# A change to a kernel

A Trainium2 kernel in Tile. Each change is traced through the code before it is run; then its result is given, and at the end why.

## The inputs

From the reference program:

~~~python
D_MODEL = 1024
BATCH = 1
SEQ = 1024
DEPTH = 2
DEC_BATCH = 8
DEC_SEQ = 8
PAST_LEN = 256
PAGE_SIZE = 128
N_A_LAYERS = DEPTH // 2
N_B_LAYERS = DEPTH - N_A_LAYERS
SSM_GROUP = 16
N_GROUPS = D_MODEL // SSM_GROUP
SSM_STATE = 64
SSM_CHUNK = 128
DT_MIN = 1e-3
DT_MAX = 1e-1
N_HEADS = 8
HEAD_DIM = 64
V_DIM = 2 * HEAD_DIM
QK_WIDTH = N_HEADS * 2 * HEAD_DIM
V_WIDTH = N_HEADS * V_DIM
D_FF = 2816
CONV_W = 3
Q_BLOCK = 128
NORM_EPS = 1e-6
kernel_name = 'yoco_s5_diffattn_convffn_step'
~~~

The reference program's inputs, by name, type and shape:

~~~text
x_prompt: float32 [1, 1024, 1024]
x_sample: float32 [8, 8, 1024]
state_ssm_re: float32 [1, 8, 64, 64]
state_ssm_im: float32 [1, 8, 64, 64]
state_conv: float32 [2, 8, 2, 5632]
cache_k: float32 [20, 128, 8, 128]
cache_v: float32 [20, 128, 8, 128]
page_table: int32 [8, 2]
a_pre_g: float32 [1, 1024]
a_post_g: float32 [1, 1024]
ssm_lam_re: float32 [1, 64, 64]
ssm_lam_im: float32 [1, 64, 64]
ssm_log_dt: float32 [1, 64]
ssm_b_re: float32 [1, 64, 64, 16]
ssm_b_im: float32 [1, 64, 64, 16]
ssm_c_re: float32 [1, 64, 16, 64]
ssm_c_im: float32 [1, 64, 16, 64]
ssm_d: float32 [1, 1024]
glu_w: float32 [1, 1024, 2048]
kv_norm_g: float32 [1024]
w_k: float32 [1024, 1024]
w_v: float32 [1024, 1024]
b_pre_g: float32 [1, 1024]
b_post_g: float32 [1, 1024]
w_q: float32 [1, 1024, 1024]
lam_q1: float32 [1, 64]
lam_k1: float32 [1, 64]
lam_q2: float32 [1, 64]
lam_k2: float32 [1, 64]
sub_g: float32 [1, 128]
w_o: float32 [1, 1024, 1024]
f_pre_g: float32 [2, 1024]
f_post_g: float32 [2, 1024]
w_up: float32 [2, 1024, 5632]
conv_w: float32 [2, 3, 5632]
conv_b: float32 [2, 5632]
w_down: float32 [2, 2816, 1024]
~~~

## The kernel

This version passes the check below. Parts that the changes do not touch are left out, as marked.

~~~python
import math
from contextlib import ExitStack
import concourse.bass as bass
import concourse.tile as tile
from concourse import mybir
from concourse.bass import ds, ts
from concourse.masks import make_identity
from concourse._compat import with_exitstack
F32 = mybir.dt.float32
BF16 = mybir.dt.bfloat16
F32R = mybir.dt.float32r
I32 = mybir.dt.int32
AF = mybir.ActivationFunctionType
ALU = mybir.AluOpType
AX = mybir.AxisListType
PSUM = bass.MemoryType.PSUM
DRAM = bass.MemoryType.DRAM
P = 128
D = 1024
KT = D // P
SEQ = 1024
NB = 8
NQ = 8
TS = NB * NQ
T = SEQ + TS
NTT = SEQ // P
G = 64
C = 16
S = 64
L = 8
NCH = SEQ // L
NU = NCH + NB
FF = 2816
F2 = 2 * FF
NF = FF // P
NH = 8
HD = 64
VD = 128
PAST = 256
EPS = 1e-6
LAM_INIT = 0.8 - 0.6 * math.exp(-0.3 * 1)
MAGIC = 12582912.0
RSQ_MAGIC = float(0x5F3759DF - (1 << 22) - (1 << 30))
TWO_PI = 6.283185
HALF_PI = 1.5707963
TG = SEQ + 10 * NB
def bc(ap, axis, n):
    a = ap.unsqueeze(axis)
    shp = list(a.shape)
    shp[axis] = n
    return a.broadcast_to(shp)
def consts():
    import numpy as np
    r = np.arange(P)
    h, j, q = r // 16, (r // 8) % 2, r % 8
    rows = np.stack([8.0 * 2.0 ** -(h + 1.0), q, j == 0, j == 1], axis=1).astype(np.float32)
    sel = ((h * NQ + q)[:, None] == np.arange(NH * NQ)[None, :]).astype(np.float32)
    return {"c_rows": rows, "c_sel": sel}
@with_exitstack
def trunk_kernel(ctx, tc, I, O):
    nc = tc.nc
    V = nc.vector
    A = nc.scalar
    PE = nc.tensor
    GP = nc.gpsimd
    uid = [0]
    def nm(s):
        uid[0] += 1
        return f"{s}_{uid[0]}"
    cpool = ctx.enter_context(tc.tile_pool(name="cpool", bufs=1))
    pspool = ctx.enter_context(tc.tile_pool(name="pspool", bufs=1, space=PSUM))
    dpool = ctx.enter_context(tc.tile_pool(name="dpool", bufs=1, space=DRAM))
    xpool = ctx.enter_context(tc.tile_pool(name="xpool", bufs=1, side="right"))
    def psum(tag="mm"):
        return pspool.tile([P, 512], F32, tag=tag, name=nm(tag), bufs=5 if tag == "mm" else 3)
    def psum_t():
        return psum("tr")
    def ctile(shape, tag, dtype=F32):
        return cpool.tile(shape, dtype, tag=tag, name=tag)
# ... lines 80 to 83 left out
    x1d = dpool.tile([T, D], F32, tag="x1d", name="x1d")
    zsd = dpool.tile([24, 96, P], F32, tag="zsd", name="zsd")
    def flat(t, n=512):
        return t[:, 0:n]
    def rstd_from(pool, ss, n, parts, tag, n_mean=D, bufs=None, pre=None, aside=False):
        kw = {"bufs": bufs} if bufs else {}
        v = pool.tile([P, n], F32, tag=tag + "v", name=nm("rv"), **kw)
        s = pool.tile([P, n], F32, tag=tag + "s", name=nm("rs"), **kw)
        r = pool.tile([P, n], F32, tag=tag + "r", name=nm("rr"), **kw)
# ... lines 93 to 110 left out
    xh = xpool.tile([P, KT, T], F32R, tag="xT_hi", name="xT_hi")
    xl = xpool.tile([P, KT, T], F32R, tag="xT_lo", name="xT_lo")
    def split_evac(hi_ap, lo_ap, ps_ap, scale=None):
        if scale is None:
            A.copy(hi_ap, ps_ap)
            V.tensor_tensor(lo_ap, ps_ap, hi_ap.bitcast(F32), ALU.subtract)
        else:
            A.mul(hi_ap, ps_ap, scale)
            V.scalar_tensor_tensor(lo_ap, ps_ap, scale, hi_ap.bitcast(F32), op0=ALU.mult, op1=ALU.subtract)
    def pexp(pool, out, x, shape, tag):
        def pt(shp, t, dtype=F32):
            return pool.tile(shp, dtype, tag=t, name=nm(t))
# ... lines 123 to 128 left out
        V.tensor_scalar(n, xc, 1.4426950408889634, MAGIC, op0=ALU.mult, op1=ALU.add)
        V.tensor_scalar(n, n, MAGIC, None, op0=ALU.subtract)
# ... lines 131 to 135 left out
        V.tensor_scalar(p2, n, 127.0, 8388608.0, op0=ALU.add, op1=ALU.mult)
        V.scalar_tensor_tensor(out, q, 1.0, p2.bitcast(F32), op0=ALU.add, op1=ALU.mult)
    def s5(then):
        with ExitStack() as c5:
            c5l = ExitStack()
            small = c5.enter_context(tc.tile_pool(name="s5small", bufs=1, side="right"))
            keep = c5l.enter_context(tc.tile_pool(name="s5keep", bufs=1))
            def kt_(shape, tag):
                return (keep if tag in ("Dt", "Yt") else small).tile(shape, F32, tag=tag, name=tag)
            xp = I["x_prompt"][0].rearrange("(k j) d -> k j d", j=L)
            xq = I["x_sample"]
            xsd = dpool.tile([TS, D], F32, tag="xsd", name="xsd")
            def smp(w):
                gw = P // NB * C
                return xsd[:, w * gw : (w + 1) * gw].rearrange("(b j) (g c) -> g b j c", j=L, c=C)
# ... lines 151 to 157 left out
            PH = kt_([P, 4, 8], "PH")
# ... lines 159 to 165 left out
            with tc.tile_pool(name="s5prep", bufs=1, reuse_waits="tile") as pr:
                def pt(shape, tag, dtype=F32):
                    return pr.tile(shape, dtype, tag=tag, name=tag)
# ... lines 169 to 183 left out
                xj = [pr.tile([P, D], F32, tag="xj", name=nm("xj"), bufs=4) for _ in range(4)]
# ... lines 185 to 195 left out
                for j in range(L):
                    if j >= 4:
                        xj.append(pr.tile([P, D], F32, tag="xj", name=nm("xj"), bufs=4))
# ... lines 199 to 250 left out
                R = pt([G, 10, S], "R")
# ... lines 252 to 288 left out
                NT = pt([G, 4, L, 2, S], "NT")
# ... lines 290 to 308 left out
                EX = pt([G, 4, 2, S], "EX")
# ... lines 310 to 366 left out
            bp = c5l.enter_context(tc.tile_pool(name="s5blk", bufs=2, reuse_waits="tile"))
            up = c5l.enter_context(tc.tile_pool(name="s5unit", bufs=2, reuse_waits="tile"))
            BG = 8
            NBK = G // BG
            NE = NCH + 1
# ... lines 372 to 374 left out
            def bt_(tag, bufs=None):
                return bp.tile([P, BG, P], F32, tag=tag, name=nm(tag), **({"bufs": bufs} if bufs else {}))
            M1s = [bt_(f"M1{i}", 1) for i in range(2)]
            Rs = [up.tile([P, 3, NE], F32, tag=f"R{i}", name=f"R{i}", bufs=1) for i in range(3)]
# ... lines 379 to 410 left out
            def load(b):
                zk = bp.tile([P, L, P], F32, tag="zk", name=nm("zk"), bufs=3)
                nc.sync.dma_start(zk, xp[:, :, b * P : (b + 1) * P])
                blocks[b] = [zk]
            def scale(b):
                xg = bt_("xg")
                zk = blocks[b][0]
                blocks[b].append(xg)
                for j in range(L):
                    A.mul(v4(xg)[:, :, j], zk[:, j].rearrange("p (g c) -> p g c", c=C), rs[:, j : j + 1])
                    if j % 4 == 3:
                        yield
            def tables(b):
                gs = slice(b * BG, (b + 1) * BG)
                def tb(w):
                    return Dt[:, w, :, gs].rearrange("p j g -> p g j").unsqueeze(3).broadcast_to([P, BG, L, C])
                def yb(w):
                    return Yt[:, w, gs].unsqueeze(2).broadcast_to([P, BG, L, C])
# ... lines 429 to 444 left out
            def lags(b):
# ... lines 446 to 455 left out
                dd = bp.tile([C, BG, C], F32, tag="dd", name=nm("dd"), bufs=1)
# ... lines 457 to 461 left out
            def ut(tag, w=P, bufs=2):
                return up.tile([P, 3, w], F32, tag=tag, name=nm(tag), bufs=bufs)
# ... lines 464 to 483 left out
            def states(k):
                b, u0, nu = units[k]
                U, M2, za = live[k]
                ps, pw = psum(), psum()
                for i in range(nu):
                    PE.matmul(ps[:, i * NU : (i + 1) * NU], M2[:, i, 0:P], U[:, i], start=True, stop=True)
                for i in range(nu):
                    PE.matmul(pw[:, i * P : (i + 1) * P], M2[:, i, 64 : 64 + P], U[:, i, NB:NU], start=True, stop=True)
                live[k] = U, za, ps, pw
            def factors(k):
                g0, nu = units[k][0] * BG + units[k][1], units[k][2]
                A.copy(Rs[k % 3][:, 0:nu, 1:NCH], bc(r8[:, g0 : g0 + nu], 2, NCH - 1))
            def scan(k):
                b, u0, nu = units[k]
                U, za, ps, pw = live[k]
                R = Rs[k % 3]
# ... lines 500 to 510 left out
                E = ut("E", NE)
# ... lines 512 to 517 left out
            def out(k):
                b, u0, nu = units[k]
                zk, xg, gn, cl, cw = blocks[b]
                M1 = M1s[b % 2]
                U, cE, sE = live.pop(k)
                g0 = b * BG + u0
                ps = psum()
# ... lines 525 to 537 left out
            def gelu(k):
                b, u0, nu = units[k]
                zk, ps = blocks[b][0], live.pop(k)
                A.activation(zk[:, :, u0 * C : (u0 + nu) * C].rearrange("p t (u c) -> p u t c", c=C),
                             ps[:, 0 : nu * P].rearrange("p (u t c) -> p u t c", t=L, c=C),
                             AF.Gelu_apprx_tanh)
                zs = up.tile([P, P], F32, tag="zs", name=nm("zs"))
                A.activation(zs[0 : 32 * nu], ps[0 : 32 * nu, 3 * P : 4 * P], AF.Gelu_apprx_tanh)
                nc.sync.dma_start(zsd[k, 0 : 32 * nu], zs[0 : 32 * nu])
            def z_out(b):
                zk = blocks.pop(b)[0]
                pz = [psum_t(), psum()]
                for jh in range(2):
# ... lines 551 to 563 left out
            with tc.manual_schedule():
                def run(*gs):
                    for g in gs:
                        next(g, None)
# ... lines 568 to 579 left out
                for k in range(-1, nun):
                    b, i = k // 3, k % 3
                    if k + 2 < nun:
                        turn(k + 2)
                    zo = z_out(b - 1) if i == b % 2 and b > 0 else iter(())
                    run(zo)
                    if k >= 0:
                        out(k)
                    if i == 1 and b + 1 < NBK:
                        lag = lags(b + 1)
                        run(lag)
# ... lines 591 to 597 left out
                    if k + 2 < nun:
                        factors(k + 2)
                    if i == b % 2 and b > 0 and b + 2 < NBK:
                        load(b + 2)
                    if i == 1 and b + 1 < NBK:
                        run(lag)
                        if b + 2 < NBK:
                            tab = tables(b + 2)
                            run(tab)
                            if b % 2 == 0:
                                ang = angles(b // 2 + 1)
                                run(ang)
                    if i == 2 and b + 2 < NBK:
                        sca = scale(b + 2)
                        run(sca, tab)
                        if b % 2 == 0:
                            run(ang)
                    if i == 0 and b + 1 < NBK:
                        run(sca, tab)
                for _ in z_out(NBK - 1):
# ... lines 618 to 625 left out
            wim = ps[0:G, S:P]
            q = slice(0, G)
            V.tensor_tensor(fs[:, 0], wre, lf[q, 0], ALU.mult)
            V.tensor_tensor(ft[:, 0], wim, lf[q, 1], ALU.mult)
# ... lines 630 to 651 left out
    wstack = ExitStack()
    pools = {}
    ORDER = [NTT] + list(range(NTT))
    ORDER_U = [0, 3, 1, 4, 2, 5, 6, NTT, 7]
    ORDER_O = [NTT, 0, 3, 1, 4, 2, 5, 6, 7]
    EARLY, LATE = ORDER_O[:5], ORDER_O[5:]
    def open_w():
        pools["w"] = wstack.enter_context(tc.tile_pool(name="wpool", bufs=1, reuse_waits="tile"))
    def open_dense():
        if "w" not in pools:
            open_w()
        pools["ph"] = wstack.enter_context(tc.tile_pool(name="phase", bufs=1, reuse_waits="tile"))
    def close_dense():
        wstack.close()
        pools.clear()
    NWX = 11
    def wslot(name, dtype=F32):
        c = pools["wc"] = (pools.get("wc", -1) + 1) % NWX
        return pools["w"].tile([P, 1024], dtype, tag=f"wx{c}", name=nm(name), bufs=1)
    def load_w(parts, gains=None):
        wp = pools["w"]
        raw = wp.tile([P, 1024], F32, tag="raw", name=nm("raw"), bufs=2)
        hi, lo = wslot("whi", F32R), wslot("wlo", F32R)
        for view, src in parts:
            nc.sync.dma_start(view(raw), src)
        if gains is not None:
            n = gains.shape[1]
            rv = raw.rearrange("p (n w) -> p n w", n=n)
            GP.tensor_tensor(rv, rv, bc(gains, 2, 1024 // n), ALU.mult)
        A.copy(hi, raw)
        V.tensor_tensor(lo, raw, hi.bitcast(F32), ALU.subtract)
        return hi, lo
    NACC, NGR = 14, 5
    def slot(tag, shape=None, dtype=F32):
        al = {"gx": "acc", "post": "acc", "junk": "gr"}
        shp, bufs = {"acc": ([P, 2 + SEQ + NB * 10], NACC), "gx": ([P, 4, 2 * P], NACC), "gr": ([P, 512], NGR),
                     "xr": ([P, D], 2), "junk": ([P, D], NGR), "post": ([P, D], NACC),
                     "cvo": ([P, 4, 18], 2), "cpar": ([P, 2 * NF, 20], 1), "ss": ([P, 1], 4)}[tag]
        tag = al.get(tag, tag)
        return pools["ph"].tile(shape or shp, dtype, tag=tag, name=nm(tag), bufs=bufs)
    def mm3(out, lh, ll, rh, rl, start, stop, skip=False):
        kw = {"skip_group_check": True} if skip else {}
        PE.matmul(out, lh, rh, start=start, stop=False, **kw)
        PE.matmul(out, lh, rl, start=False, stop=False, **kw)
        PE.matmul(out, ll, rh, start=False, stop=stop, **kw)
    def tokens(tt):
        return (tt * P, P) if tt < NTT else (SEQ, TS)
    def row_bcast(src):
        t = slot("post")
        nc.sync.dma_start(t, src.partition_broadcast(P))
        return t
    def square_sum(y, n):
        junk = slot("junk", dtype=BF16)
        ss = slot("ss")
        A.activation(junk[0:n, 0 : y.shape[1]], y, AF.Square, accum_out=ss[0:n])
        return ss[0:n]
    sums = {}
    def part(y, tt, post, cs):
        n = tokens(tt)[1]
        ss = square_sum(y, n)
        if tt in sums:
            p = sums[tt]
            V.scalar_tensor_tensor(p, ss, -0.5 / D, p, op0=ALU.mult, op1=ALU.add)
        else:
            p = sums[tt] = pools["ph"].tile([P, 1], F32, tag=f"pre{tt}", name=nm("pre"), bufs=1)[0:n]
            V.tensor_scalar(p, ss, -0.5 / D, -0.5 * EPS, op0=ALU.mult, op1=ALU.add)
        V.tensor_tensor(y, y, post[0:n, cs], ALU.mult)
    def tail_a(y, tt, post, xsrc, xdst, last=False, rest=slice(0, D), aside=False):
        t0, n = tokens(tt)
        xr = slot("xr")
        nc.sync.dma_start(xr[0:n], xsrc(tt))
        halves = (slice(512, D), slice(0, 512)) if last else (slice(0, D),)
        ss = square_sum(y[:, rest], n)
        for hs in halves if last else (rest,):
            V.tensor_tensor(y[:, hs], y[:, hs], post[0:n, hs], ALU.mult)
        r = rstd_from(pools["ph"], ss, 1, n, "n1", bufs=4, pre=sums.pop(tt, None), aside=aside)
        for hs in halves:
            V.scalar_tensor_tensor(y[:, hs], y[:, hs], r[0:n], xr[0:n, hs], op0=ALU.mult, op1=ALU.add)
            nc.sync.dma_start(xdst(tt)[:, hs], y[:, hs])
    def tail_n(y, tt, aside, gain=None):
        n = tokens(tt)[1]
        r = rstd_from(pools["ph"], square_sum(y, n), 1, n, "n1", bufs=4, aside=aside)
        if gain is None:
            A.mul(y, y, r[0:n])
        else:
            V.scalar_tensor_tensor(y, y, r[0:n], gain[0:n], op0=ALU.mult, op1=ALU.mult)
    def transposed(y, n):
        ps = psum_t()
        m = y.shape[1] // P
        for c in range(m):
            PE.transpose(ps[:, c * n : (c + 1) * n], y[:, c * P : (c + 1) * P], ident[0:n, 0:n])
        return ps[:, 0 : m * n].rearrange("p (c t) -> p c t", c=m)
    def tail_b(y, tt, scale=None):
        t0, n = tokens(tt)
        for h in range(2):
            split_evac(xh[:, 4 * h : 4 * h + 4, t0 : t0 + n], xl[:, 4 * h : 4 * h + 4, t0 : t0 + n],
                       transposed(y[:, 512 * h : 512 * h + 512], n), scale)
    HT = 384
    class Combos:
        def __init__(self):
            self.tiles = [slot("acc", [P, 3, HT], F32R) for _ in range(8)]
        def view(self, s, part, kt, n=1):
            t, a = divmod(4 * s + kt, 3)
            return self.tiles[4 * part + t][:, a : a + n]
        def rhs(self, s, kt):
            return [self.view(s, part, kt)[:, 0] for part in range(2)]
        def store(self, s, t, c0):
            k = 0
            while k < 4:
                n = min(3 - (4 * s + k) % 3, 4 - k)
                hi, lo = [self.view(s, part, k, n)[:, :, c0 : c0 + P] for part in range(2)]
                split_evac(hi, lo, t[:, k : k + n])
                k += n
        def pair(self, ya, yb, tt):
            t0 = tt * P
            tr = lambda y: transposed(y, P)
            t1, t2, t3, t4 = [slot("gr") for _ in range(4)]
            a, b = slice(0, 512), slice(512, D)
            V.tensor_tensor(t1, yb[:, a], ya[:, a], ALU.subtract)
            V.tensor_tensor(t3, yb[:, b], yb[:, a], ALU.subtract)
# ... lines 772 to 777 left out
    class Tail:
        def __init__(self):
            self.n, self.q, self.combos, self.gain, self.lag = [], [], None, None, 2
        def add(self, y, tt, *a, aside=False, **kw):
            tail_a(y, tt, *a, aside=aside, **kw)
            self.norm()
            self.n.append((y, tt, aside))
            if len(self.q) > self.lag:
                self.pop()
        def norm(self):
            for a in self.n:
                tail_n(*a, self.gain)
            self.q += [a[:2] for a in self.n]
            self.n = []
        def pop(self):
            if self.q:
                y, tt = self.q.pop(0)
                if self.combos and HT <= tt * P < 2 * HT:
                    self.combos.pair(self.first, y, tt)
                else:
                    tail_b(y, tt)
                    self.first = y
    tail = Tail()
    def x_in(tt):
        t0, n = tokens(tt)
        return I["x_prompt"][0, t0 : t0 + n] if tt < NTT else I["x_sample"].rearrange("b q d -> (b q) d")
    def x_out(tt):
        t0, n = tokens(tt)
        return O["y_prompt"][0, t0 : t0 + n] if tt < NTT else O["y_sample"].rearrange("b q d -> (b q) d")
    def x_scr(buf):
        def f(tt):
            t0, n = tokens(tt)
            return buf[t0 : t0 + n]
        return f
    def sample_pair(t=None):
        t = slot("gx", [P, KT, 2 * TS], F32R) if t is None else t
        A.copy(t[:, :, 0:TS], xh[:, :, SEQ:T].bitcast(F32))
        V.tensor_copy(t[:, :, TS : 2 * TS], xl[:, :, SEQ:T].bitcast(F32))
        return t
    def tok_mm(tt, units, xsx):
        t0, n = tokens(tt)
        ps = psum()
        for kt in range(KT):
            wh, wl = (u[:, kt % 2] for u in units[kt // 2])
            if n == P:
                mm3(ps, xh[:, kt, t0 : t0 + n], xl[:, kt, t0 : t0 + n], wh, wl, kt == 0, kt == KT - 1)
            else:
                PE.matmul(ps, xsx[:, kt], wh, start=kt == 0, stop=False)
                PE.matmul(ps, xsx[:, kt], wl, start=False, stop=kt == KT - 1)
        return ps
    def half_units(wsrc, half, gains=lambda k2: None):
        wv = wsrc.rearrange("(kt p) f -> p kt f", p=P)
        u3 = lambda t: t.rearrange("p (k f) -> p k f", f=512)
        hs = slice(half * 512, half * 512 + 512)
        units = []
        for k2 in range(KT // 2):
            hi, lo = load_w([(u3, wv[:, 2 * k2 : 2 * k2 + 2, hs])], gains(k2))
            units.append((u3(hi), u3(lo)))
        return units
    def fold_sample(dst, ps, t=None):
        t = slot("gr") if t is None else t
        A.copy(t[0:TS], ps[TS : 2 * TS])
        V.tensor_tensor(dst, ps[0:TS], t[0:TS], ALU.add)
    def glu_units(q):
        wv = I["glu_w"][0].rearrange("(kt p) f -> p kt f", p=P)
        u4 = lambda t: t.rearrange("p (k s f) -> p k s f", k=2, s=2)
        u3 = lambda t: t.rearrange("p (k f) -> p k f", k=2)
        us = []
        for k2 in range(KT // 2):
            hi, lo = load_w([(lambda r, s=s: u4(r)[:, :, s],
                              wv[:, 2 * k2 : 2 * k2 + 2, s * D + q * 256 : s * D + (q + 1) * 256])
                             for s in range(2)])
            us.append((u3(hi), u3(lo)))
        return us
    def glu(ws):
        zt = slot("acc")[0:TS, 0:D]
        zv = zt.rearrange("r (b g c) -> r b g c", g=8, c=16)
        for u in range(3):
            for j in range(min(3, 8 - 3 * u)):
                zs = zsd.rearrange("(b u) r w -> u r b w", u=3)[u, 32 * j : 32 * j + NB]
                nc.sync.dma_start(zv[:, :, 3 * u + j], zs.rearrange("s b (t c) -> (s t) b c", c=16))
        post = row_bcast(I["a_post_g"][0])
        tail.gain = row_bcast(I["f_pre_g"][0])
        ao = {}
        for q, tts, end in ((0, ORDER_U, ()), (1, ORDER_U, ()), (2, EARLY, ()), (3, ORDER_O, EARLY), (2, LATE, LATE)):
            if q or end:
                ws = glu_units(q)
            qs_ = slice(q * 256, (q + 1) * 256)
            for tt in tts:
                t0, n = tokens(tt)
                if tt in EARLY and q == 0 or tt in LATE and end is LATE:
                    ao[tt] = slot("acc")
                if end is LATE:
                    for cs in (slice(0, 512), slice(768, D)):
                        nc.sync.dma_start(ao[tt][:, cs], aod[t0 : t0 + n, cs])
                if q == 0 and tt == ORDER_U[4]:
                    tail_b(zt, NTT)
                    xsx = sample_pair()
                ps = tok_mm(tt, ws, None if n == P else xsx)
                if n < P:
                    g = slot("gr")[0:n]
                    fold_sample(g, ps)
                else:
                    g = ps
                sg = slot("gr")[0:n]
                A.activation(sg[:, 0:256], g[:, 256:512], AF.Sigmoid)
                yq = ao[tt][0:n, qs_] if tt in ao else sg[:, 256:512]
                V.tensor_tensor(yq, g[:, 0:256], sg[:, 0:256], ALU.mult)
                if tt in end:
                    if tt == 0:
                        tail.combos = Combos()
                    tail.add(ao[tt][0:n, 0:D], tt, post, x_in, x_scr(x1d), rest=qs_, aside=tt in EARLY)
                else:
                    part(yq, tt, post, qs_)
                    if tt in LATE:
                        nc.sync.dma_start(aod[t0 : t0 + n, qs_], yq)
                        tail.norm()
                        tail.pop()
            if q == 0:
                conv_params(0)
                lam_column(cpool)
        tail.norm()
    NPAR = 20
    NCV = 18
    LORD = (NTT, 0, 2, 4, 6)
    def conv_params(i):
        cpar = slot("cpar")
        pools["cpar"] = cpar
        for q in range(6):
            fq = min(8, 2 * NF - 8 * q)
            fs = slice(q * 8 * P, (q * 8 + fq) * P)
            rows = slot("xr")
            nc.sync.dma_start(rows[0:3, 0 : fq * P], I["conv_w"][i, :, fs])
            nc.sync.dma_start(rows[3:4, 0 : fq * P], I["conv_b"][i : i + 1, fs])
# ... lines 912 to 918 left out
    def ffn_up(i, down):
        cp = pools["cpar"]
        tail.gain = None
        wv = I["w_up"][i].rearrange("(kt p) f -> p kt f", p=P)
# ... lines 923 to 925 left out
        def inputs(f):
            raws, hbs = [], []
            for s in range(2):
                raw = pools["w"].tile([P, 1024], F32, tag="raw", name=nm("raw"), bufs=2)
                rv = u3(raw)
                nc.sync.dma_start(rv, wv[:, :, s * FF + f * P : s * FF + (f + 1) * P])
                raws.append(rv)
            a11, a12, a21, a22 = [r[:, 4 * k : 4 * k + 4] for r in raws for k in range(2)]
            s12, s34 = u3(slot("xr")), u3(slot("xr"))
            s1, s2, s3, s4 = [t[:, 4 * k : 4 * k + 4] for t in (s12, s34) for k in range(2)]
            V.tensor_tensor(s1, a21, a22, ALU.add)
# ... lines 937 to 944 left out
            for s in range(2):
                hb = slot("acc")
                hs = hb[:, 2 + SEQ :].rearrange("p (b r) -> p b r", r=10)
                GP.memset(hb[:, 0:2], 0.0)
                GP.tensor_copy(hs[:, :, 0:2], cp[:, s * NF + f, 4:NPAR].rearrange("p (b r) -> p b r", r=2))
                hbs.append(hb)
            st[f] = ws, hbs, []
        def prod(ps, w, k0, rhs, start):
            for k in range(4):
                rh, rl = rhs(k)
                mm3(ps[:, 0:HT], w[0][:, k0 + k], w[1][:, k0 + k], rh, rl, start and k == 0, k == 3, True)
        def x(k0, t0):
            return lambda k: (xh[:, k0 + k, t0 : t0 + HT], xl[:, k0 + k, t0 : t0 + HT])
        NAHEAD = 1
        def first(f):
            (wg, w12, w34, wv_), (hg, hv), _ = st[f]
            lo, hi = slice(2, 2 + HT), slice(2 + HT, 2 + 2 * HT)
            p1, p2, p3 = psum(), psum(), psum()
            v1, v2, v3 = [t[:, 0:HT] for t in (p1, p2, p3)]
# ... lines 964 to 984 left out
            yield
        def rest(f, s):
            ws, hbs, _ = st[f]
            hi, lo = ws[3 * s]
            hb = hbs[s]
            n0, wd = 2 * HT, T - 2 * HT
            hs = hb[:, 2 + SEQ :].rearrange("p (b r) -> p b r", r=10)
            ps = psum()
            for kt in range(KT):
                mm3(ps[:, 0:wd], hi[:, kt], lo[:, kt], xh[:, kt, n0:T], xl[:, kt, n0:T], kt == 0, kt == KT - 1)
            wp = SEQ - n0
            A.copy(hb[:, 2 + n0 : 2 + SEQ], ps[:, 0:wp])
            A.copy(hs[:, :, 2:10], ps[:, wp:wd].rearrange("p (b q) -> p b q", q=NQ))
        def conv(f, s):
            _, hbs, hcs = st[f]
            if s == 0 and f % 2 == 0:
                cvos[f] = slot("cvo")
            cvo = cvos[f - f % 2]
            ft = s * NF + f
            hb = hbs[s]
            hs = hb[:, 2 + SEQ :].rearrange("p (b r) -> p b r", r=10)
            hc = slot("acc")[:, 0:TG]
            A.activation(hc, hb[:, 2 : 2 + TG], AF.Identity, bias=cp[:, ft, 3:4], scale=cp[:, ft, 2:3])
            for tap in (1, 0):
# ... lines 1009 to 1011 left out
            GP.tensor_copy(co[:, 0:2], hb[:, SEQ : SEQ + 2])
            GP.tensor_copy(co[:, 2:NCV].rearrange("p (b r) -> p b r", r=2), hs[:, :, 8:10])
            if s == 0:
                A.activation(hc, hc, AF.Gelu_apprx_tanh)
            hcs.append(hc)
        def outputs(f):
            hcs = st.pop(f)[2]
            V.tensor_tensor(hcs[1], hcs[0], hcs[1], ALU.mult)
            nc.sync.dma_start(gd[f, :, 0:TG], hcs[1])
            if f % 2 == 1:
                cvo = cvos.pop(f - 1)
                ps = psum_t()
                for j in range(4):
                    PE.transpose(ps[0:NCV, j * P : (j + 1) * P], cvo[:, j], ident)
                cr = slot("gr")
                A.copy(cr[0:NCV], ps[0:NCV])
                crv = cr.rearrange("r (s f) -> r s f", s=2)
                fs = slice((f - 1) * P, (f + 1) * P)
                nc.sync.dma_start(O["conv_prompt"][i, 0].rearrange("r (s f) -> r s f", s=2)[:, :, fs], crv[0:2])
                nc.sync.dma_start(O["conv_sample"][i].rearrange("b r (s f) -> (b r) s f", s=2)[:, :, fs],
# ... lines 1032 to 1034 left out
        for _ in range(3):
            next(g)
            tail.pop()
        while tail.q:
            tail.pop()
        for s in range(2):
            rest(0, s)
            conv(0, s)
        outputs(0)
        for f in range(NAHEAD, NF):
# ... lines 1045 to 1047 left out
            for s, _ in enumerate(first(f)):
                rest(f, s)
                conv(f, s)
            outputs(f)
        tail.combos = None
    class Down:
        WOP = ("b11", "t1", "t2", "b21", "b22", "t3", "t4")
        AOP = {"b11": 0, "b21": 1, "t4": 2, "t1": 3, "t2": 4, "t3": 5, "b22": 6}
        def __init__(self, i):
            self.wv = I["w_down"][i].rearrange("(f p) d -> p f d", p=P)
            last = i == 0
            self.plan = [("p", 0, 2)] + [("s", f, 4) for f in (2, 6, 10, 14)] + [("p" if last else "s", 18, 4)]
            self.steps = []
            for c, (kind, f0, nf) in enumerate(self.plan):
                self.steps += [(c, tt) for tt in (ORDER if kind == "p" else LORD if c == len(self.plan) - 1 else (0, 2, 4, NTT, 6))]
            self.gx, self.ws, self.loads = {}, {}, {}
            fh, fl = [t.rearrange("p k t -> p (k t)") for t in (xh, xl)]
# ... lines 1065 to 1070 left out
        def weights(self, c):
# ... lines 1072 to 1079 left out
            for e in range(2):
                raw = [pools["w"].tile([P, 1024], F32, tag="raw", name=nm("raw"), bufs=2) for _ in range(2)]
                for k in range(2):
                    nc.sync.dma_start(raw[k], self.wv[:, f0 + 2 * e + k])
                t12, t34 = slot("xr"), slot("xr")
                v = {n: r[:, 512 * k : 512 * k + 512] for n, r, k in
                     (("b11", raw[0], 0), ("b12", raw[0], 1), ("b21", raw[1], 0), ("b22", raw[1], 1),
                      ("t1", t12, 0), ("t2", t12, 1), ("t3", t34, 0), ("t4", t34, 1))}
                dif = {"t1": ("b12", "b11"), "t2": ("b22", "t1"), "t3": ("b22", "b12"), "t4": ("b21", "t2")}
# ... lines 1089 to 1101 left out
        def load(self, c, n=99):
            if c < len(self.plan):
                if c not in self.loads:
                    self.loads[c] = self.weights(c)
                for _ in range(n):
                    if next(self.loads[c], 0) == 0:
                        break
        def piece(self):
            self.np = (self.np + 1) % 10
            return self.pc[self.np] if self.np < 7 else slot("acc", dtype=F32R)[:, 0:896]
        def upto(self, k):
            while self.staged <= min(k, len(self.steps) - 1):
                self.stage(self.staged)
                self.staged += 1
        def stage(self, k):
            c, tt = self.steps[k]
            kind, f0, nf = self.plan[c]
            t0, n = tokens(tt)
            if kind == "p" or tt == NTT:
                w = n if tt < NTT else 10 * NB
                if k == 1:
                    gr = self.gr0[:, 2 * P : 4 * P].rearrange("p (f t) -> p f t", f=2)
                else:
                    self.gr0 = gr = slot("xr" if k in (2, 3) else "gr")
                    gr = gr[:, 0 : nf * w].rearrange("p (f t) -> p f t", f=nf)
                if c:
                    gx = slot("gx", dtype=F32R)
                elif k < 2:
                    gx = slot("gr", [P, 2, 2 * P], F32R)
                else:
                    gx = self.first[(k + 1) % 3][:, 0 : 4 * P].rearrange("p (f t) -> p f t", f=2)
                if tt < NTT:
                    nc.sync.dma_start(gr, gd[f0 : f0 + nf, :, t0 : t0 + n].rearrange("f p t -> p f t"))
                    split_evac(gx[:, 0:nf, 0:n], gx[:, 0:nf, n : 2 * n], gr)
                else:
                    e = TG - 2 - SEQ
                    nc.sync.dma_start(gr[:, :, 0:e], gd[f0 : f0 + nf, :, SEQ + 2 : TG].rearrange("f p t -> p f t"))
                    q4 = lambda a, r: a.rearrange("p f (b q) -> p f b q", q=r)
                    split_evac(q4(gx[:, 0:nf, 0:n], NQ), q4(gx[:, 0:nf, n : 2 * n], NQ),
                               q4(gr, 10)[:, :, :, 0:NQ])
                self.gx[k] = gx
                return
            self.gx[k] = []
            for e in range(2):
                gr = slot("gr", [P, 2, 2 * P])
                nc.sync.dma_start(gr, gd[f0 + 2 * e : f0 + 2 * e + 2, :, t0 : t0 + 2 * P].rearrange("f p t -> p f t"))
                hi, lo = [self.piece().rearrange("p (o t) -> p o t", t=P) for _ in range(2)]
                sr = slot("gr").rearrange("p (o t) -> p o t", t=P)
                a11, a21, a12, a22 = [gr[:, f, P * h : P * h + P] for f in range(2) for h in range(2)]
                s1, s2, s3, s4 = [sr[:, o] for o in range(4)]
                GP.tensor_tensor(s1, a21, a22, ALU.add)
                GP.tensor_tensor(s2, s1, a11, ALU.subtract)
                GP.tensor_tensor(s3, a11, a21, ALU.subtract)
                GP.tensor_tensor(s4, a12, s2, ALU.subtract)
                split_evac(hi[:, 0:2], lo[:, 0:2], gr[:, :, 0:P])
                split_evac(hi[:, 2], lo[:, 2], a22)
                split_evac(hi[:, 3:7], lo[:, 3:7], sr)
                self.gx[k].append((hi, lo))
        def begin(self):
            self.load(0)
            self.upto(1)
    def ffn_down(dn, i, xsrc, xdst, norm):
        acc = {}
        post = [None]
        nch = len(dn.plan)
        def done(tt):
            n = tokens(tt)[1]
            y = acc[tt][0:n, 0:D]
            if n < P:
                u = slot("xr")
                A.copy(u[0:n], acc[tt][n : 2 * n, 0:D])
                V.tensor_tensor(y, y, u[0:n], ALU.add)
            if norm:
                tail.add(y, tt, post[0], xsrc, xdst)
            else:
                tail_a(y, tt, post[0], xsrc, xdst, tt == NTT - 1)
        def plain(k, c, tt):
            kind, f0, nf = dn.plan[c]
            n = tokens(tt)[1]
            if c == 0:
                acc[tt] = slot("acc")
            gx, ws = dn.gx.pop(k), dn.ws[c]
            pa = [psum(), psum()]
            for f in range(nf):
                wh, wl = ws[f]
                st, sp = f == 0, f == nf - 1
                if n == P:
                    seq = ((gx[:, f, 0:P], wh), (gx[:, f, 0:P], wl), (gx[:, f, P : 2 * P], wh))
                else:
                    seq = ((gx[:, f, 0 : 2 * n], wh), (gx[:, f, 0 : 2 * n], wl))
                for j, (lt, wt) in enumerate(seq):
                    for h in range(2):
                        PE.matmul(pa[h], lt, wt[:, h * 512 : (h + 1) * 512],
                                  start=st and j == 0, stop=sp and j == len(seq) - 1)
            for h in range(2):
                a = acc[tt][:, h * 512 : (h + 1) * 512]
                if c == 0:
                    A.copy(a, pa[h])
                else:
                    V.tensor_tensor(a, pa[h], a, ALU.add)
        def add(tt, h, ps):
            a = acc[tt][:, h * 512 : (h + 1) * 512]
            V.tensor_tensor(a, ps, a, ALU.add)
        def sample(k, c):
            gx, ws = dn.gx.pop(k), dn.ws[c]
            def prod(ps, o, w, start):
                for e in range(2):
                    for j in range(2):
                        PE.matmul(ps, gx[:, 2 * e + o, 0 : 2 * TS], ws[e, w][j], start=start and e + j == 0,
                                  stop=e + j == 2, skip_group_check=True)
            p1, p2 = psum(), psum()
            prod(p1, 0, "b11", True)
            add(NTT, 1, p1)
            prod(p2, 0, "t1", True)
            prod(p2, 1, "b22", False)
            add(NTT, 1, p2)
            prod(p1, 1, "b21", False)
            add(NTT, 0, p1)
        def pair(k, c, ta):
            gx, ws = dn.gx.pop(k), dn.ws[c]
            def prod(ps, w, start):
                for e in range(2):
                    (ah, al), (wh, wl) = gx[e], ws[e, w]
                    o = dn.AOP[w]
                    mm3(ps, ah[:, o], al[:, o], wh, wl, start and e == 0, e == 1, True)
            p1, p2 = psum(), psum()
            prod(p1, "b11", True)
            add(ta, 0, p1)
            yield
            prod(p2, "t1", True)
            add(ta + 1, 1, p2)
            yield
            yield
            prod(p1, "t2", False)
            add(ta, 1, p1)
            yield
            p3 = psum()
            prod(p3, "b21", True)
            add(ta, 0, p3)
            yield
            prod(p2, "b22", False)
            add(ta, 1, p2)
            yield
            prod(p1, "t3", False)
            add(ta + 1, 1, p1)
            yield
            prod(p1, "t4", False)
            add(ta + 1, 0, p1)
            yield
        rest, ends = [], []
        def flush():
            while rest:
                g, cn = rest.pop()
                next(g)
                dn.load(cn, 1)
        def finish():
            while ends:
                done(ends.pop(0))
        for k, (c, tt) in enumerate(dn.steps):
            kind, f0, nf = dn.plan[c]
            if c == nch - 1 and post[0] is None:
                post[0] = row_bcast(I["f_post_g"][i])
            if kind == "p":
                dn.upto(k + 2)
                plain(k, c, tt)
                flush()
                if c == 0:
                    dn.load(1, 2)
            elif tt == NTT:
                sample(k, c)
                flush()
                dn.upto(k + 1)
                finish()
            else:
                last = tt == 6
                g = pair(k, c, tt)
                for j in range(7):
                    if j == 2:
                        flush()
                        dn.upto(k + 1)
                        if not (norm is False and last):
                            finish()
                    next(g)
                    if last and j != 2:
                        dn.load(c + 1, 1)
                if not last:
                    dn.load(c + 1, 1 if norm and c == nch - 2 else (3, 2, 2)[tt // 2])
                rest.append((g, c + 1 if last else nch))
            if c == nch - 1:
                ends += [tt] if kind == "p" or tt == NTT else [tt, tt + 1]
                if kind == "p":
                    finish()
        flush()
        finish()
        tail.norm()
    def lam_column(lp):
        for t, src in ((kvgc, I["kv_norm_g"]), (bpgc, I["b_pre_g"][0])):
            g = slot("gr")
            nc.sync.dma_start(g[:, 0:KT], src.rearrange("(kt p) -> p kt", p=P))
            A.copy(t, g[:, 0:KT])
        pr_ = lp.tile([P, 2], F32, tag="lpr", name="lpr")
        for k in range(2):
            t = slot("gr")
            a, b = t[:, 0:HD], t[:, HD : 2 * HD]
            nc.sync.dma_start(a, I[f"lam_q{k + 1}"][0].partition_broadcast(P))
# ... lines 1307 to 1309 left out
        e = lp.tile([P, 2], F32, tag="le", name="le")
        pexp(lp, e, pr_, [P, 2], "lx")
        V.tensor_tensor(nlam, e[:, 1:2], e[:, 0:1], ALU.subtract)
        V.tensor_scalar(nlam, nlam, -LAM_INIT, None, op0=ALU.add)
        g = slot("gr")
        nc.sync.dma_start(g[:, 0:1], I["sub_g"][0].rearrange("(e o) -> e o", o=1))
        V.tensor_scalar(sgc, g[:, 0:1], 1.0 - LAM_INIT, None, op0=ALU.mult)
    NK = PAST + NQ
    class Samples:
        def __init__(self, pool):
            self.pool = pool
            t = self.t = lambda shape, tag, bufs=1: pool.tile(shape, F32, tag=tag, name=nm(tag), bufs=bufs)
            cst = t([P, 4], "cst")
            GP.dma_start(cst, I["c_rows"])
            cut = lambda w, *ns: [w[:, sum(ns[:i]) : sum(ns[: i + 1])] for i in range(len(ns))]
            bs, s0, s1, self.sel, self.sq, c0 = cut(slot("acc"), NK, NK, NK, NH * NQ, VD, TS)
            c1, *obs = cut(slot("acc"), TS, *[2 * VD] * 4)
            self.sts, self.cbs = (s0, s1), (c0, c1)
            self.obs = [o.rearrange("p (g e) -> p g e", e=VD) for o in obs]
# ... lines 1329 to 1337 left out
            self.pgt = pool.tile([1, NB * 2], I32, tag="pgt", name="pgt", bufs=1)
            GP.dma_start(self.pgt, I["page_table"].rearrange("b n -> (b n)").rearrange("(o x) -> o x", o=1))
            self.kT, self.st, self.w = {}, {}, {}
        def queries(self, qtok):
# ... lines 1342 to 1349 left out
            for j in range(2):
                s = slice(64 * j, 64 * j + 64)
                for hp in range(2):
                    c0 = hp * 16 + j * 8
                    for g in range(2):
                        A.copy(self.qb[g][s, :, hp::2, c0 : c0 + 8], pv[s, 4 * g : 4 * g + 4, hp::2])
        def new_keys(self):
            ks = slot("acc")[0:TS, 0:D]
            nc.sync.dma_start(ks, kd[SEQ:T])
            self.ksT = slot("cpar", [P, NH, TS])
            ps = psum_t()
            for h in range(NH):
                PE.transpose(ps[:, h * TS : (h + 1) * TS], ks[:, h * P : (h + 1) * P], ident[0:TS, 0:TS])
            V.tensor_copy(self.ksT, ps.rearrange("p (h t) -> p h t", t=TS))
        def page(self, cache, b, n):
            t = slot("acc")
            pg = nc.sync.value_load(self.pgt[0:1, 2 * b + n : 2 * b + n + 1], min_val=0,
                                    max_val=I["cache_k"].shape[0] - 1)
            nc.sync.dma_start(t[:, 0:D], I[cache][ds(pg, 1)].rearrange("o p h e -> (o p) (h e)"))
            return t
        def keys(self, b):
            kp = [self.page("cache_k", b, n) for n in range(2)]
            kT = [slot("acc", [P, 4, NK]) for _ in range(2)]
            for n in range(2):
                for hh in range(2):
# ... lines 1375 to 1383 left out
        def scores(self, b):
            kT = self.kT.pop(b)
            ps = psum()
            for hp in range(2):
# ... lines 1388 to 1400 left out
        def weights(self, b):
            st, cb = self.st.pop(b)
            ps = psum_t()
            for n in range(3):
                w = min(P, NK - n * P)
                PE.matmul(ps[0:w, n * TS : (n + 1) * TS], st[:, n * P : n * P + w], cb, start=True, stop=True)
            if b % 4 == 0:
                self.wt = slot("xr", [P, 4, 3, TS])
            wt = self.wt[:, b % 4]
            A.copy(wt[:, 0:2], ps[:, 0 : 2 * TS].rearrange("p (n t) -> p n t", t=TS))
            A.copy(wt[0:NQ, 2], ps[0:NQ, 2 * TS : 3 * TS])
            self.w[b] = wt
        def values(self, b):
            wt = self.w.pop(b)
            vp = [self.page("cache_v", b, n) for n in range(2)] + [slot("acc")]
            nc.sync.dma_start(vp[2][0:NQ, 0:D], vd[SEQ + b * NQ : SEQ + (b + 1) * NQ])
            ps = psum()
# ... lines 1418 to 1436 left out
    def kv_proj(sa):
# ... lines 1438 to 1445 left out
        u3 = lambda t: t.rearrange("p (k f) -> p k f", f=512)
        qtok = [slot("acc")[0:TS, 0:512] for _ in range(2)]
        def q_steps():
            for half in range(2):
                ps = psum()
                for k2 in range(KT // 2):
                    raw = pools["w"].tile([P, 1024], F32, tag="raw", name=nm("raw"), bufs=2)
                    hi, lo = slot("xr", dtype=F32R), slot("xr", dtype=F32R)
                    nc.sync.dma_start(u3(raw), wq[:, 2 * k2 : 2 * k2 + 2, half * 512 : half * 512 + 512])
                    split_evac(hi, lo, raw)
                    yield
                    for i in range(2):
# ... lines 1458 to 1463 left out
        for wname, oname, scr in (("w_k", "k", kd), ("w_v", "v", vd)):
            op = O[oname + "_prompt"][0].rearrange("t h e -> t (h e)")
            os_ = O[oname + "_sample"].rearrange("b q h e -> (b q) (h e)")
            for half in range(2):
                ws = half_units(I[wname], half, kvg)
                hs = slice(half * 512, half * 512 + 512)
                for tt in ORDER:
                    t0, n = tokens(tt)
                    ps = tok_mm(tt, ws, xsx)
                    o = slot("gr")
                    if n == P:
                        A.copy(o, ps)
                    else:
                        fold_sample(o[0:n], ps)
                    nc.sync.dma_start(scr[t0 : t0 + n, hs], o[0:n])
                    nc.sync.dma_start(op[t0 : t0 + n, hs] if tt < NTT else os_[:, hs], o[0:n])
                    tail.pop()
# ... lines 1481 to 1500 left out
    def attention():
        with ExitStack() as ca:
            ap1 = ca.enter_context(tc.tile_pool(name="att1", bufs=1, reuse_waits="tile"))
            ap = ca.enter_context(tc.tile_pool(name="att", bufs=1, reuse_waits="tile"))
            def at(shape, tag, bufs=1, dtype=F32, pool=None):
                return (pool or ap).tile(shape, dtype, tag=tag, name=nm(tag), bufs=bufs)
            wq = I["w_q"][0].rearrange("(kt p) f -> p kt f", p=P)
            heads = {}
            QY = (1, 3, 5)
            def bias(h):
                tb = at([P, SEQ], "tb", 2, pool=ap1)
                if h == 0:
                    GP.iota(tb, pattern=[[4, SEQ]], base=-4 * (SEQ - P), channel_multiplier=-4,
                            allow_small_or_imprecise_dtypes=True)
                    GP.affine_select(tb[:, SEQ - P :], tb[:, SEQ - P :], pattern=[[-1, P]], compare_op=ALU.is_ge,
                                     fill=-1e32, base=0, channel_multiplier=1)
                else:
                    GP.tensor_scalar(tb, heads[h - 1]["tb"], 0.5, None, op0=ALU.mult)
                return tb
            def values_in(h):
                v = heads[h]["v"] = at([P, NTT, VD], f"v{h % 2}")
                (nc.sync if h else GP).dma_start(v, vd[0:SEQ, h * P : (h + 1) * P].rearrange("(n p) e -> p n e", p=P))
            def prep(h):
                hc = slice(h * P, (h + 1) * P)
                H = heads[h] = {}
# ... lines 1526 to 1569 left out
            def row_in(tt):
                t0, n = tokens(tt)
                e = D if tt == NTT else D - 2 * P
                rows[tt] = at([P, D], ("kr", "row")[tt % 2])
                nc.sync.dma_start(rows[tt][0:n, 0:e], od[t0 : t0 + n, 0:e])
            def row_T(tt):
                t = rows.pop(tt)
                if tt < NTT:
                    for h in (NH - 2, NH - 1):
                        A.copy(t[:, h * P : (h + 1) * P], heads[h]["oh"][:, tt])
                tail_b(t[0 : tokens(tt)[1]], tt, sgc)
            us = []
            def o_weights(k2):
                wv = I["w_o"][0].rearrange("(kt p) f -> p kt f", p=P)
                tags = (("qwh", "qwl"), ("kh00", "kh10"), ("kl00", "kl10"), ("qx00", "qx10"))[k2]
                raw = at([P, 2, 512], "qraw")
                hi, lo = [at([P, 2, 512], t, 1, F32R) for t in tags]
                nc.sync.dma_start(raw, wv[:, 2 * k2 : 2 * k2 + 2, 0:512])
                A.copy(hi, raw)
                (GP if k2 < OWG else V).tensor_tensor(lo, raw, hi.bitcast(F32), ALU.subtract)
                us.append((hi, lo))
            def o_half(tt, us, xsx):
                t0, n = tokens(tt)
                ps = tok_mm(tt, us, xsx)
                o = at([P, 512], "oo", 2)
                if n == P:
                    A.copy(o, ps)
                else:
                    fold_sample(o[0:n], ps, at([P, 512], "oo", 2))
                (GP if tt in OL else nc.scalar).dma_start(yod[t0 : t0 + n], o[0:n])
            def stage_a(h, i):
                H = heads[h]
# ... lines 1602 to 1604 left out
                S_ = [at([P, SEQ], f"S{j}", 4) for j in range(2)]
# ... lines 1606 to 1621 left out
            def stage_b(h, i, S_, sl, mid=None):
                H = heads[h]
# ... lines 1624 to 1657 left out
            LA = 3
            OL = (0,)
            OWG = 4
            OWN = (-3, -2, -1, 0)
            STEPS = [0, 1, 1, 2, 2, 3, 3, 4, 4, 4]
            steps = {}
            QORD = [0, 1, 2, 3, 4, 5, 6, 7]
# ... lines 1665 to 1695 left out
                    def mid():
                        if i == NTT - 2:
                            o_half(NTT, us, sample_pair(at([P, KT, 2 * TS], "v0", 1, F32R)))
                        elif i + 2 in EARLY:
                            o_half(i + 2, us, None)
# ... lines 1701 to 1709 left out
        post = row_bcast(I["b_post_g"][0])
# ... lines 1711 to 1744 left out
    dtile = lambda name, shape: dpool.tile(shape, F32, tag=name, name=name)
# ... lines 1746 to 1758 left out
    def glu_first():
        open_w()
        first["ws"] = glu_units(0)
# ... lines 1762 to 1767 left out
    with tc.tile_pool(name="satt", bufs=1, reuse_waits="tile") as sp:
# ... lines 1769 to 1777 left out
_INS = ["x_prompt", "x_sample", "state_ssm_re", "state_ssm_im", "state_conv", "cache_k", "cache_v", "page_table",
# ... lines 1779 to 1781 left out
_OUTS = [("y_prompt", (1, SEQ, D)), ("y_sample", (NB, NQ, D)), ("ssm_re_prompt", (1, 1, G, S)),
# ... lines 1783 to 1785 left out
def kernel(**inputs):
# ... lines 1787 to 1790 left out
    arrays, I, O = {}, {}, {}
    for name, a in [(n, inputs[n]) for n in _INS] + list(consts().items()):
        a = np.ascontiguousarray(a)
        arrays[f"in_{name}_dram"] = a
        I[name] = nc.dram_tensor(f"in_{name}_dram", a.shape, mybir.dt.from_np(a.dtype), kind="ExternalInput").ap()
    for name, shape in _OUTS:
        O[name] = nc.dram_tensor(f"out_{name}_dram", shape, F32, kind="ExternalOutput").ap()
# ... lines 1798 to 1802 left out
~~~

## The check

Each version is built for the chip and then run in the instruction-level simulator with its race detector on. The run must end, and the outputs must be finite and agree with the reference within bounds. A version can fail by a data race, a semaphore race, a deadlock, NaN or inf, wrong values, a read of memory that it has not written, or a refusal by the build. The simulator fills memory that was never written with NaN and refuses most reads of bytes that still belong to an earlier tile. Tile gives a tile its slot at its first write; tiles of one tag take their slots in the order in which the code first writes them, while other ready work may be reordered; a deadlock over slots is found when the kernel is built.

## Change 1, to the kernel above

~~~diff
--- before.py
+++ after.py
@@ -716,10 +716,11 @@
             p = sums[tt] = pools["ph"].tile([P, 1], F32, tag=f"pre{tt}", name=nm("pre"), bufs=1)[0:n]
             V.tensor_scalar(p, ss, -0.5 / D, -0.5 * EPS, op0=ALU.mult, op1=ALU.add)
         V.tensor_tensor(y, y, post[0:n, cs], ALU.mult)
-    def tail_a(y, tt, post, xsrc, xdst, last=False, rest=slice(0, D), aside=False):
+    def tail_a(y, tt, post, xsrc, xdst, last=False, rest=slice(0, D), aside=False, xr=None):
         t0, n = tokens(tt)
-        xr = slot("xr")
-        nc.sync.dma_start(xr[0:n], xsrc(tt))
+        if xr is None:
+            xr = slot("xr")
+            nc.sync.dma_start(xr[0:n], xsrc(tt))
         halves = (slice(512, D), slice(0, 512)) if last else (slice(0, D),)
         ss = square_sum(y[:, rest], n)
         for hs in halves if last else (rest,):
@@ -1161,9 +1162,15 @@
             self.load(0)
             self.upto(1)
     def ffn_down(dn, i, xsrc, xdst, norm):
-        acc = {}
+        acc, res = {}, {}
         post = [None]
         nch = len(dn.plan)
+        def fetch(j):
+            if not norm and j <= NTT:
+                tt = ORDER[j]
+                r = slot("xr") if j % 2 else pools["w"].tile([P, 1024], F32, tag="raw", name=nm("raw"), bufs=2)
+                nc.sync.dma_start(r[0 : tokens(tt)[1]], xsrc(tt))
+                res[tt] = r
         def done(tt):
             n = tokens(tt)[1]
             y = acc[tt][0:n, 0:D]
@@ -1174,7 +1181,8 @@
             if norm:
                 tail.add(y, tt, post[0], xsrc, xdst)
             else:
-                tail_a(y, tt, post[0], xsrc, xdst, tt == NTT - 1)
+                tail_a(y, tt, post[0], xsrc, xdst, tt == NTT - 1, xr=res.pop(tt))
+                fetch(ORDER.index(tt) + 4)
         def plain(k, c, tt):
             kind, f0, nf = dn.plan[c]
             n = tokens(tt)[1]
@@ -1261,6 +1269,8 @@
             kind, f0, nf = dn.plan[c]
             if c == nch - 1 and post[0] is None:
                 post[0] = row_bcast(I["f_post_g"][i])
+                for j in range(4):
+                    fetch(j)
             if kind == "p":
                 dn.upto(k + 2)
                 plain(k, c, tt)
~~~

### Trace

1. Inventory of the diff.
   - Hunk 1: `tail_a` takes an optional `xr`. The tag `xr` tile and its load are made only when none is passed.
   - Hunk 2: `ffn_down` gains `res` and `fetch(j)`. Odd j takes a tag `xr` tile (pool "phase", 2 bufs) and even j takes a tag `raw` tile (pool "wpool", 2 bufs). Each is filled by a DMA from `xsrc(tt)`.
   - Hunk 3: `done` passes `res.pop(tt)` and then calls `fetch(ORDER.index(tt) + 4)`.
   - Hunk 4: at the first step of the last chunk, after `row_bcast`, `fetch(0..3)` is called.

2. Shapes and names. `raw` is [P, 1024] F32 and `xr` is [P, D] F32 with D = 1024. `xr[0:n, hs]` is therefore in range for both, and the load fills `0 : tokens(tt)[1]`, which is exactly the n rows read. For norm true, `fetch` does nothing and `done` takes the `tail.add` branch, which passes no `xr`, so `tail_a` loads its own. Only the norm false call changes. The `ffn_down` call lines are left out, but the `else` branch and `norm is False` show that such a call is intended.

3. Is every `res[tt]` present when popped? ORDER = [8, 0, 1, ..., 7].
   - The initial fetches give j=0: tt 8, j=1: tt 0, j=2: tt 1, j=3: tt 2.
   - `done(8)` has index 0 and fetches j=4 (tt 3). `done(0)` fetches j=5 (tt 4). `done(3)` has index 4 and fetches j=8 (tt 7). `done(4)` would fetch j=9, which `j <= NTT` stops.
   - `ends` fills in the order 8, (0,1), (2,3), (4,5), (6,7) under LORD, or in ORDER under "p". Each pop finds its tile, with no KeyError.

4. Rotation of `raw`. The tiles are j=0 (tt 8), 2 (tt 1), 4 (tt 3), 6 (tt 5), 8 (tt 7). j=4 is written after `tail_a(8)` in code, and j=0 has its last read there. j=6 comes from `done(1)`, after the last read of j=2. Taken alone, this chain is consistent: two live, and the third comes after the first's last reader.

5. Rotation of `xr` by `fetch` alone. The tiles are j=1 (tt 0), 3 (tt 2), 5 (tt 4), 7 (tt 6). j=5 comes from `done(0)`, after the last read of j=1. This is also consistent alone.

6. Does anything else take `xr` between the fetches and their readers? `done` itself does: for n < P it runs `u = slot("xr")`, `A.copy(u[0:n], acc[tt][n : 2 * n, 0:D])`, `V.tensor_tensor(y, y, u[0:n], ALU.add)`. For tt = NTT, n = 64, so this branch runs, whatever norm is. `stage` takes `xr` only for k in (2, 3), far before the last chunk.

7. First writes of tag `xr` from the top of the last chunk, with 2 slots:
   - a: DMA for j=1, residual of tt 0, last reader the `scalar_tensor_tensor` in `tail_a(0)`.
   - b: DMA for j=3, residual of tt 2, last reader in `tail_a(2)`.
   - c: `A.copy(u...)` in `done(NTT)`.
   Both slots are held by a and b when c wants one. c cannot start until `tail_a(0)` or `tail_a(2)` has read its residual. Before the change no residual was loaded early: `u` was written and read, and `tail_a(NTT)` took the next slot, so there was no such hold.

8. Can `tail_a(0)` run ahead of c? Other ready work may be reordered, so this must be tested by data and by tags.
   - `tail_a(0)` reads `xr` with the scalar `r[0:n]`, which `rstd_from` forms from `ss`, which `square_sum` writes with `accum_out=ss[0:n]`. `ss` comes from `slot("ss")`, tag `ss`, 4 bufs.
   - In code order, the `ss` tile of `tail_a(NTT)` is first written before the `ss` tile of `tail_a(0)`. Tiles of one tag are first written in code order, so free `ss` slots do not let tt 0 pass.
   - The `ss` write of tt NTT is an activation over `y[:, rest]`, with y = `acc[NTT][0:64]`. That y is written by the `V.tensor_tensor(y, y, u[0:n], ...)` above, so the activation must follow it.
   - That addition needs `u`, which is c.
   The `junk` tile, tag `gr`, imposes the same order: the junk of NTT is first written before the junk of tt 0, by the same activation.

9. The cycle written out: c (`A.copy` to u) waits for the release of a or b. The release of a waits for `tail_a(0)`'s final multiply-add; that waits for r(0), then for `ss`(0), then for `ss`(NTT), then for y(NTT) + u, then for c. The release of b goes through `tail_a(2)`, whose `ss` comes later still. Both exits lead back to c.

10. Could c come before b? `fetch(3)` is executed at the first step of the chunk, ahead of `sample` or `plain` and of every `done` there. Its DMA depends on nothing computed in the chunk, and code order within the tag puts it before u. Does the kind of the last chunk matter? If it is "s", LORD starts with NTT; if "p", ORDER starts with NTT. `done(NTT)` is first in both, so the cycle holds for either.

11. Remaining place: `flush()` in that first step calls `dn.load(cn, 1)` for a generator left from the preceding pair, which may still write `xr` or `raw` tiles after the fetches. The yields in `weights` are left out, so this is not counted. Hunk 1's default path is unchanged for the `Tail` users. SBUF use does not grow: both tags and their buffer counts existed.

12. Weighing. No race or unwritten read was found in the residual loads: shapes, names and pop order agree. The fault is the slot cycle on tag `xr`, where two residuals are pinned across the fold of the sample rows, which needs a third `xr` tile before either can be consumed. It follows from tag order and data dependence on every schedule, and it is found when the kernel is built, before any value is computed. The forecast is a deadlock.

Verdict before the run: it deadlocks (chance of passing: 4 in 100).

### Result

The version deadlocked.

~~~text
DeadlockException: Deadlock detected!
Tile raw_4242_25214 (needed by I-25215, InstDMACopy from kernel.py::1172) is waiting for a slot of tag 'raw' of pool 'wpool' (bufs=2); all of that tag's slots are held by raw_4217_25084, raw_4219_25088.
Tile xr_4236_25194 (needed by I-25195, InstTensorCopy from kernel.py::1179) is waiting for a slot of tag 'xr' of pool 'phase' (bufs=2); all of that tag's slots are held by xr_4218_25086, xr_4220_25090.
If the tiles on a line above must be live at the same time, raise bufs= for their tag or give some of them another tag.
  line 1808, in kernel: with tile.TileContext(nc, schedule_with_timeline_sim=True) as tc:
~~~

## Trying a fix

Step 9 found it: `xr_4236` is `u`, and `xr_4218` and `xr_4220` are the residuals j=1 and j=3. `raw_4242` is j=4, waiting downstream for `tail_a(NTT)`. One `xr` slot must stay free until the fold, so only `fetch(3)` moves behind it.

~~~diff
--- before.py
+++ after.py
@@ -1179,4 +1179,5 @@
                 A.copy(u[0:n], acc[tt][n : 2 * n, 0:D])
                 V.tensor_tensor(y, y, u[0:n], ALU.add)
+                fetch(3)
             if norm:
                 tail.add(y, tt, post[0], xsrc, xdst)
@@ -1270,5 +1271,5 @@
             if c == nch - 1 and post[0] is None:
                 post[0] = row_bcast(I["f_post_g"][i])
-                for j in range(4):
+                for j in range(3):
                     fetch(j)
             if kind == "p":
~~~

Tag `xr` is now first written in the order j=1, `u`, j=3, j=5, j=7. `u` takes the second slot, j=3 waits only for the fold, and j=5 follows `tail_a(0)`. The `raw` order is unchanged, and tt 2 is fetched well before its `done`. No space is added. The remaining risk is the left-out part of `weights`, whose last step is flushed after the first fetches, or a second fault hidden by the deadlock. Chance of passing: 88 in 100.

The patched version passed the check.

The patched version passes, so this build finds no slot cycle and the `weights` worry in the forecast, a guess at left-out lines, did not come true; it was not run on a chip. The patch cures the fault. It delays the early load of one residual: tt 2's now follows the fold of the sample rows, still ahead of the `done` calls for tt 0, 1 and 2. A third `xr` buffer, untried, would cost 4 KiB more per partition.

## Why change 1 failed

By the check's text and the message, tiles of one tag are first written in code order; a tile that finds all slots of its tag held waits for a release, and the build refuses a cycle of such waits. Before the change, `tail_a` took its residual tile itself, after the fold in `done`, so no residual of this call held an `xr` slot while `u` needed one.

On a chip. The build stops while the instructions are being ordered, so no program exists and nothing reaches a chip.

The trace in hindsight. Steps 6 to 9 decided it, and they hold. Steps 4 and 5 treat the fetch rotation as sound alone; the patched version, which keeps it and only moves j = 3 behind the fold, agrees. Step 11 left open whether `flush()` takes `xr` or `raw` tiles through `weights`, part of which is left out. The message settles this much: the waiting `xr` tile is needed by the copy at the fold, not by a weight step.

To carry over. When a load is moved earlier into a tag with a fixed number of slots, list every other first write of that tag between the load and its last reader, including short-lived scratch in a branch taken by only one token tile, and, where the slots do not suffice for all of them at once, check whether that reader depends on the scratch, by data or through the first-write order of another tag.
